# Conditioned layer: convolution and state-space mixer, top-k router, expert products

A Trainium2 kernel in raw Bass, and a series of changes to it. Each change is traced through the code, then its result is given.

The mixer modulates the transposed input, splits inputs and weights into a rounded high part and a low remainder, and multiplies them on the tensor engine as three products per contraction block. The sync engine streams weight units into the four slots of `raw` and condition units into the eight slots of `craw`; the scalar engine makes the high parts, gpsimd the low parts of the weights, and the vector engine those of the inputs; it also does convolutions, dt arithmetic, state updates and norms. Condition columns are summed on the vector engine, or multiplied directly on the tensor engine where `on_pe` selects them, and land in `bank[5]`. The router then computes queries and gates, and the experts accumulate gated products over all eight PSUM banks. Counting semaphores, one per kind of event or load slot, order the hand-overs between engines within each `nc.Block()`, and `link` orders dependent vector instructions.

## The inputs

The reference program's inputs, by name, type and shape:

~~~text
x: float32 [1, 512, 1024]
c: float32 [1, 1024]
w_cond: float32 [1, 1024, 6144]
b_cond: float32 [1, 6144]
w_in: float32 [1, 1024, 5648]
sc_conv_w: float32 [1, 3, 1024]
ssm_conv_w: float32 [1, 4, 1536]
ssm_conv_b: float32 [1, 1536]
dt_bias: float32 [1, 16]
a_log: float32 [1, 16]
d_skip: float32 [1, 16]
sc_norm_w: float32 [1, 1024]
ssm_norm_w: float32 [1, 1024]
w_out: float32 [1, 2048, 1024]
ln1_g: float32 [1, 1024]
ln1_b: float32 [1, 1024]
w_query: float32 [1, 1024, 2048]
sub_keys1: float32 [1, 8, 128, 128]
sub_keys2: float32 [1, 8, 128, 128]
expert_u: float32 [1, 16384, 1024]
expert_v: float32 [1, 16384, 1024]
ln2_g: float32 [1, 1024]
ln2_b: float32 [1, 1024]
~~~

## The kernel

This version passes the check below. Parts that the changes do not touch are left out, as marked.

~~~python
from contextlib import ExitStack
import concourse.bass as bass
from concourse import mybir
F32 = mybir.dt.float32
F32R = mybir.dt.float32r
U32 = mybir.dt.uint32
ALU = mybir.AluOpType
ACT = mybir.ActivationFunctionType
AX_X = mybir.AxisListType.X
P = 128
T, D = 512, 1024
TT, KD = T // P, D // P
HD = 64
SH = 16
NG = 2
HPG = SH // NG
GW = HPG * HD
KX = 12
NSC = 8
K_SC, K_SSM = 3, 4
HEADS, TOPK, NKEYS = 8, 16, 128
PICKS = HEADS * TOPK
LN_EPS, RMS_EPS = 1e-5, 1e-6
ALPHA = 2.0 ** 0.25
FLOOR = -3.0e38
RAW = 4
CSLOTS = 8
def mixer(nc, a, x_tm, cond, ident, eps_tile):
    with ExitStack() as ctx:
        def sb(name, shape, dt=F32):
            return ctx.enter_context(nc.sbuf_tensor(name, shape, dt))
        def sem(name):
            return ctx.enter_context(nc.semaphore(name))
        bank = [ctx.enter_context(nc.psum_tensor(f"mix_bank{i}", [P, 512], F32)) for i in range(8)]
# ... lines 35 to 76 left out
        with nc.sbuf_tensor("decay", [P, SH, P], F32) as decay:
            pass
        yhi = sb("ymix_hi", [P, 2, T], F32R)
        ylo = sb("ymix_lo", [P, 2, T], F32R)
        xT = x_tm[:, :, :].rearrange("p c d -> p (c d)").rearrange("p (k t) -> p k t", t=T)
        loaded = [sem(f"w_loaded{i}") for i in range(RAW)]
        c_loaded = [sem(f"cond_loaded{i}") for i in range(CSLOTS)]
        s = {n: sem("m_" + n) for n in (
            "xT_in", "x_in", "wdt_in", "c_in", "par_in", "consts", "pads_zero", "cact", "cond_sum", "cond_mm",
            "cond_out", "u1", "u1hi", "u1lo", "hi", "lo", "unit", "wdt_hi", "wdt_lo", "xbc_copied", "conv_done",
            "xbc_act", "dt_rows", "dt_copied", "dt_mm", "dt_x", "dt_exp", "dt_w", "dt_ln", "adt", "z_out", "cum_mm", "cums", "ecums",
            "c_copied", "h_used", "ysc", "ysq", "mean_mm", "mean_out", "rstd", "ysc_norm", "xtr_mm", "x_copied",
            "xdt", "xde", "xskip", "row_mm", "seg", "dexp", "cb_mm", "btm", "cbm", "weights", "st_mm", "st_out",
            "yd_mm", "yo_mm", "yo_out", "y_gated", "ysum", "yln", "yrstd", "yn", "ytr_mm", "yT", "gate_mm", "gate",
            "yhi", "ylo", "tile_mm", "out", "chain")}
        XBC0, Z0, SC0 = 0, KX, KX + NG * 4
        OUT0 = SC0 + 3 * NSC
        UNITS = OUT0 + 16
        CA, CB = 16, 32
        CX = CB // 2
        def unit_dram(n):
            if n < Z0:
                return a["w_xbc"][n]
            if n < SC0:
                return a["w_z"][n - Z0]
            if n < OUT0:
                return a["w_sc"][n - SC0]
            return a["w_out"][n - OUT0]
        def cond_units_at(n):
            if n < KX:
                return range(CA + CX * n // KX, CA + CX * (n + 1) // KX)
            rest = CB - CX
            return range(CA + CX + rest * (n - KX) // (SC0 - KX), CA + CX + rest * (n - KX + 1) // (SC0 - KX))
        def on_pe(i):
            return i < CA and i % 3 == 1
        def sums(i):
            return sum(not on_pe(u) for u in range(i + 1))
        def cs(c):
            return slice(c * P, (c + 1) * P)
        def per_head(ap, c, g):
            return ap[:, c, g * HPG:(g + 1) * HPG].unsqueeze(2).to_broadcast([P, HPG, HD])
        def heads(ap):
            return ap.rearrange("p (h d) -> p h d", d=HD)
        with nc.Block() as block:
            @block.sync
            def _(sp):
                sp.dma_start(cact[:, 0, :], a["cT"]).then_inc(s["c_in"], 16)
                def load_cond(i):
                    if i >= CSLOTS:
                        sp.wait_ge(s["cond_mm"], i - CSLOTS + 1)
                    sp.dma_start(craw[:, i % CSLOTS, :], a["w_cond"][i].rearrange("p k n -> p (k n)"))\
                        .then_inc(c_loaded[i % CSLOTS], 16)
                for i in range(CA):
                    load_cond(i)
                    if i == CSLOTS - 1:
                        sp.dma_start(xT, a["xT"]).then_inc(s["xT_in"], 16)
                for n in range(UNITS):
                    if n >= RAW:
                        sp.wait_ge(s["lo"], n - RAW + 1)
                    sp.dma_start(raw[:, n % RAW, :], unit_dram(n).rearrange("p k n -> p (k n)"))\
                        .then_inc(loaded[n % RAW], 16)
                    if n < SC0:
                        for i in cond_units_at(n):
                            load_cond(i)
                    if n == SC0:
                        sp.wait_ge(s["u1lo"], KD)
                        sp.dma_start(x_tm[:, :, :], a["x"].rearrange("b (c p) d -> p (b c) d", p=P))\
                            .then_inc(s["x_in"], 16)
            @block.gpsimd
            def _(pool):
                pool.memset(ident[:, :], 0.0).then_inc(s["consts"], 1)
                pool.memset(tri[:, :], 1.0).then_inc(s["consts"], 1)
                pool.memset(ones[:, :], 1.0).then_inc(s["consts"], 1)
# ... lines 150 to 157 left out
                pool.affine_select(out=tri[:, :], in_=tri[:, :], compare_op=ALU.is_ge, fill=0.0, base=0,
                                   pattern=[[1, P]], channel_multiplier=-1).then_inc(s["consts"], 1)
                pool.wait_ge(s["wdt_hi"], 1)
                pool.tensor_tensor(wdtlo[:, :, :], wdt[:, :, :], wdthi[:, :, :].bitcast(F32), ALU.subtract)\
                    .then_inc(s["wdt_lo"], 1)
                def split_lo(n):
                    pool.wait_ge(s["hi"], n + 1)
                    if n >= 2:
                        pool.wait_ge(s["unit"], n - 1)
                    pool.tensor_tensor(wlo[:, n % 2, :], raw[:, n % RAW, :], whi[:, n % 2, :].bitcast(F32),
                                       ALU.subtract).then_inc(s["lo"], 1)
                def leaving(c):
                    pool.wait_ge(s["ecums"], 1)
                    pool.wait_ge(s["xdt"], NG * c + NG)
                    if c:
                        pool.wait_ge(s["st_mm"], NG * c)
                    for g in range(NG):
                        pool.tensor_tensor(heads(xde[:, g * GW:(g + 1) * GW]), heads(xdt[:, g * GW:(g + 1) * GW]),
                                           per_head(ecums[:, 2], c, g), ALU.mult).then_inc(s["xde"], 1)
                def skip(c):
                    for g in range(NG):
# ... lines 179 to 197 left out
            def _(act):
# ... lines 199 to 206 left out
                act.dma_start(wdt[:, :, :], a["w_dt"]).then_inc(s["wdt_in"], 16)
                act.wait_ge(s["c_in"], 16)
                act.activation(cact[:, 1, :], cact[:, 0, :], ACT.Silu).then_inc(s["cact"], 1)
                act.wait_ge(s["wdt_in"], 16)
                act.activation(wdthi[:, :, :], wdt[:, :, :], ACT.Copy).then_inc(s["wdt_hi"], 1)
                act.wait_ge(s["par_in"], 16 * 9)
                def split_hi(n):
                    if n >= UNITS:
                        return
                    act.wait_ge(loaded[n % RAW], 16 * (n // RAW + 1))
                    if n >= 2:
                        act.wait_ge(s["unit"], n - 1)
                    act.activation(whi[:, n % 2, :], raw[:, n % RAW, :], ACT.Copy).then_inc(s["hi"], 1)
                split_hi(0)
                split_hi(1)
                for k in range(KD):
                    act.wait_ge(s["u1"], k + 1)
                    act.activation(u1hi[:, k, :], xT[:, k, :], ACT.Copy).then_inc(s["u1hi"], 1)
                def conv_silu(m):
                    act.wait_ge(s["conv_done"], m + 1)
                    act.activation(xbcT[:, m, :], conv[:, m % 2, :], ACT.Silu, bias=ssb[:, m:m + 1])\
                        .then_inc(s["xbc_act"], 1)
                act.wait_ge(s["pads_zero"], 1)
                for m in range(KX):
                    split_hi(XBC0 + m + 1) if m else None
                    act.wait_ge(s["unit"], XBC0 + m + 1)
                    if m >= 2:
                        act.wait_ge(s["conv_done"], m - 1)
                    act.activation(pad[:, m % 2, K_SSM - 1:], bank[m % 4][:, :], ACT.Copy).then_inc(s["xbc_copied"], 1)
                    if m:
                        conv_silu(m - 1)
                split_hi(Z0 + 1)
                act.wait_ge(s["dt_rows"], 1)
                act.activation(x_c[0:SH, 0:T], bank[4][0:SH, :], ACT.Copy).then_inc(s["dt_copied"], 1)
                conv_silu(KX - 1)
                for n in range(Z0, SC0):
                    if n > Z0:
                        split_hi(n + 1)
                    if (n - Z0) % 4 == 3:
                        half = (n - Z0) // 4
                        act.wait_ge(s["unit"], n + 1)
                        if n == SC0 - 1:
                            split_hi(SC0 + 1)
                        for c in range(TT):
                            act.activation(zs[:, c, half * 512:(half + 1) * 512], bank[c][:, :], ACT.Silu)\
                                .then_inc(s["z_out"], 1)
                act.wait_ge(s["dt_x"], 2)
                act.activation(dtb[:, 2], dtb[:, 1], ACT.Exp).then_inc(s["dt_exp"], 1)
                act.activation(dtb[:, 7, 0, :], rows[:, 1, :], ACT.Exp).then_inc(s["dt_exp"], 1)
                act.wait_ge(s["dt_w"], 1)
                act.activation(dtb[:, 4], dtb[:, 3], ACT.Ln).then_inc(s["dt_ln"], 1)
                eps_rms = eps_tile[:, 0:1]
                def sc_rstd(j):
                    act.wait_ge(s["mean_mm"], j + 1)
                    if j:
                        act.wait_ge(s["ysc_norm"], j)
                    act.activation(rs[:, :], bank[5][:, :], ACT.Ln, bias=eps_rms).then_inc(s["mean_out"], 1)
                    act.wait_ge(s["mean_out"], j + 1)
                    act.activation(rs[:, :], rs[:, :], ACT.Exp, scale=-0.5).then_inc(s["rstd"], 1)
                def chunk_copies(c):
# ... lines 267 to 274 left out
                    if c:
                        act.wait_ge(s["st_mm"], NG * c)
                    act.activation(btm[:, :], bank[5][:, 0:NG * P], ACT.Copy).then_inc(s["btm"], 1)
                def decays(c):
                    for q in range(4):
# ... lines 280 to 294 left out
                for j in range(NSC):
# ... lines 296 to 302 left out
                    if j:
                        act.wait_ge(s["h_used"], j)
                    act.activation(csb[:, :], bank[0][:, :], ACT.Copy).then_inc(s["c_copied"], 1)
                    if j:
                        sc_rstd(j - 1)
# ... lines 308 to 315 left out
                    if j == 0:
                        act.wait_ge(s["cums"], 2)
                        act.activation(ecums[:, :, :, :], cums[:, :, :, :], ACT.Exp).then_inc(s["ecums"], 1)
                    if j % 2 == 0:
                        chunk_copies(j // 2)
                for h in range(2):
                    act.wait_ge(s["gate_mm"], h + 1)
                    act.activation(state[:, h * 512:(h + 1) * 512], bank[6 + h][:, :], ACT.Copy)\
                        .then_inc(s["gate"], 1)
                def split_y(k):
                    if k >= NSC:
                        act.wait_ge(s["yT"], NG * TT)
                    act.wait_ge(s["ysc_norm"], min(k + 1, NSC))
                    if k >= 2:
                        act.wait_ge(s["unit"], OUT0 + k - 1)
                    act.activation(yhi[:, k % 2, :], ymixT[:, k, :], ACT.Copy).then_inc(s["yhi"], 1)
                split_y(0)
                sc_rstd(NSC - 1)
                split_y(1)
                for k in range(2, 16):
                    split_hi(OUT0 + k)
                    split_y(k)
            @block.vector
            def _(dve):
                links = [0]
                def link(ins):
                    links[0] += 1
                    ins.then_inc(s["chain"], 1)
                    dve.wait_ge(s["chain"], links[0])
                link(dve.memset(eps_tile[:, 0:1], RMS_EPS))
                link(dve.memset(eps_tile[:, 1:2], LN_EPS))
                dve.memset(pad[:, :, 0:K_SSM - 1], 0.0).then_inc(s["pads_zero"], 1)
                dve.wait_ge(s["cact"], 1)
                def sum_cond(i):
                    if on_pe(i):
                        return
                    dve.wait_ge(c_loaded[i % CSLOTS], 16 * (i // CSLOTS + 1))
                    if i >= CSLOTS:
                        dve.wait_ge(s["cond_mm"], i - CSLOTS + 1)
                    o = csum[:, i % CSLOTS, :]
                    link(dve.tensor_scalar(o, craw[:, i % CSLOTS, 0:P], cact[:, 1, 0:1], None, ALU.mult))
                    for k in range(1, KD):
                        ins = dve.scalar_tensor_tensor(out=o, in0=craw[:, i % CSLOTS, k * P:(k + 1) * P],
                                                       scalar=cact[:, 1, k:k + 1], in1=o, op0=ALU.mult, op1=ALU.add)
                        if k < KD - 1:
                            link(ins)
                    ins.then_inc(s["cond_sum"], 1)
                for i in range(CA):
                    sum_cond(i)
                dve.wait_ge(s["par_in"], 16 * 9)
                dve.wait_ge(s["cond_mm"], CA)
                dve.tensor_tensor(cond[:, 0:CA], bank[5][:, 0:CA], bcond[:, 0:CA], ALU.add).then_inc(s["cond_out"], 1)
                dve.wait_ge(s["cond_out"], 1)
                link(dve.tensor_scalar(cond[:, 8:16], cond[:, 8:16], 1.0, None, ALU.add))
                dve.wait_ge(s["xT_in"], 16)
                def u1_lo(k):
                    dve.wait_ge(s["u1hi"], k + 1)
                    dve.tensor_tensor(u1lo[:, k, :], xT[:, k, :], u1hi[:, k, :].bitcast(F32), ALU.subtract)\
                        .then_inc(s["u1lo"], 1)
                for k in range(KD):
                    dve.tensor_scalar(xT[:, k, :], xT[:, k, :], cond[:, 8 + k:9 + k], cond[:, k:k + 1],
# ... lines 377 to 380 left out
                for m in range(KX):
# ... lines 382 to 384 left out
                    if m >= 2:
                        dve.wait_ge(s["xbc_act"], m - 1)
                    o = conv[:, m % 2, :]
                    link(dve.tensor_scalar(o, pad[:, m % 2, 0:T], ssw[:, m, 0:1], None, ALU.mult))
                    for k in range(1, K_SSM):
                        ins = dve.scalar_tensor_tensor(out=o, in0=pad[:, m % 2, k:k + T], scalar=ssw[:, m, k:k + 1],
                                                       in1=o, op0=ALU.mult, op1=ALU.add)
                        if k < K_SSM - 1:
                            link(ins)
                    ins.then_inc(s["conv_done"], 1)
                dve.wait_ge(s["dt_mm"], 1)
                link(dve.tensor_tensor(dtb[:, 0], bank[6][:, 0:TT * SH].rearrange("p (c h) -> p c h", h=SH),
                                       rows[:, 0:1, :].to_broadcast([P, TT, SH]), ALU.add))
                dve.tensor_scalar(dtb[:, 5], dtb[:, 0], -1.0, None, ALU.mult).then_inc(s["dt_x"], 1)
                dve.wait_ge(s["dt_x"], 1)
                dve.tensor_tensor(dtb[:, 1], dtb[:, 0], dtb[:, 5], ALU.min).then_inc(s["dt_x"], 1)
                for n in range(Z0, SC0):
                    for i in cond_units_at(n):
                        sum_cond(i)
                dve.wait_ge(s["cond_mm"], CA + CB)
                dve.tensor_tensor(cond[:, CA:48], bank[5][:, CA:48], bcond[:, CA:48], ALU.add).then_inc(s["cond_out"], 1)
                dve.wait_ge(s["cond_out"], 2)
                for lo in (16, 32, 40):
                    dve.tensor_scalar(cond[:, lo:lo + 8], cond[:, lo:lo + 8], 1.0, None, ALU.add)\
                        .then_inc(s["cond_out"], 1)
                dve.wait_ge(s["dt_exp"], 2)
                dve.tensor_scalar(dtb[:, 3], dtb[:, 2], 1.0, None, ALU.add).then_inc(s["dt_w"], 1)
                dve.wait_ge(s["dt_w"], 1)
                link(dve.tensor_scalar(dtb[:, 5], dtb[:, 3], -1.0, None, ALU.add))
                link(dve.tensor_tensor(dtb[:, 6], dtb[:, 2], dtb[:, 5], ALU.subtract))
# ... lines 415 to 417 left out
                link(dve.tensor_tensor(dtb[:, 6], dtb[:, 6], dtb[:, 5], ALU.add))
                dve.wait_ge(s["dt_ln"], 1)
                link(dve.tensor_tensor(dt[:, :, :], dtb[:, 4], dtb[:, 6], ALU.add))
                link(dve.tensor_tensor(dtb[:, 5], dt[:, :, :], dtb[:, 7, 0:1, :].to_broadcast([P, TT, SH]), ALU.mult))
                dve.tensor_scalar(adt[:, :, :], dtb[:, 5], -1.0, None, ALU.mult).then_inc(s["adt"], 1)
                dve.wait_ge(s["cum_mm"], 2)
                dve.tensor_copy(cums[:, 0:2, :, :], bank[7][:, 0:2 * TT * SH]
                                .rearrange("p (r c h) -> p r c h", r=2, h=SH)).then_inc(s["cums"], 1)
                dve.wait_ge(s["cums"], 1)
                dve.tensor_tensor(cums[:, 2], cums[:, 1], cums[:, 0], ALU.subtract).then_inc(s["cums"], 1)
                def sc_conv(j):
                    n = SC0 + 3 * j
# ... lines 430 to 442 left out
                def sc_out(j):
                    dve.wait_ge(s["unit"], SC0 + 3 * j + 3)
                    dve.tensor_tensor(ymixT[:, j, :], bank[2][:, :], conv[:, j % 2, :], ALU.mult)\
                        .then_inc(s["ysc"], 1)
                def sc_norm(j):
                    dve.wait_ge(s["rstd"], j + 1)
                    dve.scalar_tensor_tensor(out=ymixT[:, j, :], in0=ymixT[:, j, :], scalar=scn[:, j:j + 1],
                                             in1=rs[:, :], op0=ALU.mult, op1=ALU.mult).then_inc(s["ysc_norm"], 1)
# ... lines 451 to 490 left out
                def part2(c):
                    if c < TT - 1:
                        state_update(c, 0)
                    if c:
                        dve.wait_ge(s["ytr_mm"], NG * c)
                        for g in range(NG):
                            dve.wait_ge(s["yo_mm"], NG * (c - 1) + g + 1)
                            dve.tensor_tensor(heads(y[:, g * GW:(g + 1) * GW]), heads(bank[6 + g][:, :]),
                                              per_head(ecums[:, 0], c, g), ALU.mult).then_inc(s["yo_out"], 1)
                        dve.wait_ge(s["yo_out"], NG * c)
                        for g in range(NG):
# ... lines 502 to 511 left out
                    if c < TT - 1:
                        state_update(c, 1)
                def chunk_norm(c):
                    dve.wait_ge(s["yrstd"], c + 1)
                    link(dve.tensor_scalar(y[:, 0:GW], y[:, 0:GW], ssum[:, 1, 0:1], None, ALU.mult))
                    dve.tensor_scalar(y[:, GW:D], y[:, GW:D], ssum[:, 1, 1:2], None, ALU.mult).then_inc(s["yn"], 1)
                def part3(c):
                    for g in range(NG):
                        dve.wait_ge(s["ytr_mm"], NG * c + g + 1)
                        dve.tensor_tensor(ymixT[:, 8 + 4 * g:12 + 4 * g, cs(c)],
                                          bank[3 + g][:, :].rearrange("p (j t) -> p j t", t=P),
                                          ssn[:, 4 * g:4 * g + 4].unsqueeze(2).to_broadcast([P, 4, P]), ALU.mult)\
                            .then_inc(s["yT"], 1)
                for j in range(NSC):
# ... lines 526 to 535 left out
                    sc_out(j)
                    if j % 2 == 0:
                        part1(j // 2)
                def split_y(k):
                    dve.wait_ge(s["yhi"], k + 1)
                    if k >= 2:
                        dve.wait_ge(s["unit"], OUT0 + k - 1)
                    dve.tensor_tensor(ylo[:, k % 2, :], ymixT[:, k, :], yhi[:, k % 2, :].bitcast(F32), ALU.subtract)\
                        .then_inc(s["ylo"], 1)
                chunk_norm(TT - 1)
                split_y(0)
                part3(TT - 1)
                sc_norm(NSC - 1)
                for k in range(1, 16):
                    split_y(k)
                dve.wait_ge(s["x_in"], 16)
                dve.wait_ge(s["gate"], 2)
                for c in range(TT):
                    dve.wait_ge(s["tile_mm"], c + 1)
                    for h in range(2):
                        hs = slice(h * 512, (h + 1) * 512)
                        link(dve.tensor_tensor(y[:, hs], bank[2 * c + h][:, :], state[:, hs], ALU.mult))
                    xs = x_tm[:, c, :]
                    dve.scalar_tensor_tensor(out=xs, in0=xs, scalar=ALPHA, in1=y[:, :], op0=ALU.mult, op1=ALU.add)\
# ... lines 560 to 562 left out
            def _(pe):
                pe.wait_ge(s["consts"], 8)
                def cond_column(i):
                    if on_pe(i):
                        pe.wait_ge(c_loaded[i % CSLOTS], 16 * (i // CSLOTS + 1))
                        for k in range(KD):
                            ins = pe.matmul(bank[5][:, i:i + 1], craw[:, i % CSLOTS, k * P:(k + 1) * P],
                                            cact[:, 1, k:k + 1], start=(k == 0), stop=(k == KD - 1))
                        ins.then_inc(s["cond_mm"], 1)
                        return
                    pe.wait_ge(s["cond_sum"], sums(i))
                    pe.matmul(bank[5][:, i:i + 1], csum[:, i % CSLOTS, :], ones[:, 0:1], start=True, stop=True)\
                        .then_inc(s["cond_mm"], 1)
                def channel_unit(n, b, each_k=None):
                    pe.wait_ge(s["lo"], n + 1)
                    for k in range(KD):
                        ks = slice(k * P, (k + 1) * P)
# ... lines 580 to 585 left out
                    ins.then_inc(s["unit"], 1)
                pe.wait_ge(s["cact"], 1)
                for i in range(CA):
                    cond_column(i)
                for m in range(KX):
                    if m >= 4:
                        pe.wait_ge(s["xbc_copied"], m - 3)
                    channel_unit(XBC0 + m, m % 4, (lambda k: pe.wait_ge(s["u1lo"], k + 1)) if m == 0 else None)
                    if m == 0:
                        pe.wait_ge(s["cond_out"], 1)
                    else:
                        for i in cond_units_at(XBC0 + m - 1):
                            cond_column(i)
                pe.wait_ge(s["wdt_lo"], 1)
                for k in range(KD):
                    for left, right in ((wdthi, u1hi), (wdthi, u1lo), (wdtlo, u1hi)):
                        ins = pe.matmul(bank[4][0:SH, :], left[:, k, :], right[:, k, :],
                                        start=(k == 0 and left is wdthi and right is u1hi),
                                        stop=(k == KD - 1 and left is wdtlo))
                ins.then_inc(s["dt_rows"], 1)
                for n in range(Z0, SC0):
                    q = (n - Z0) % 4
                    pe.wait_ge(s["lo"], n + 1)
                    for c in range(TT):
                        if q == 0:
                            if n == Z0:
                                pe.wait_ge(s["xbc_copied"], KX - 3 + c)
                            else:
                                pe.wait_ge(s["z_out"], c + 1)
                        for k in range(2):
                            kk = 2 * q + k
                            for left, right in ((u1hi, whi), (u1hi, wlo), (u1lo, whi)):
                                ins = pe.matmul(bank[c][:, :], left[:, kk, cs(c)],
                                                right[:, n % 2, k * 512:(k + 1) * 512],
                                                start=(kk == 0 and left is u1hi and right is whi),
                                                stop=(kk == KD - 1 and left is u1lo))
                    ins.then_inc(s["unit"], 1)
                    if n == Z0:
                        pe.wait_ge(s["dt_copied"], 1)
                        for c in range(TT):
                            ins = pe.transpose(bank[6][:, c * SH:(c + 1) * SH], x_c[0:SH, cs(c)], ident[0:SH, 0:SH])
                        ins.then_inc(s["dt_mm"], 1)
                    for i in cond_units_at(n - 1):
                        cond_column(i)
                def sc_mean(j):
                    pe.wait_ge(s["ysq"], j + 1)
                    if j % 2 == 0:
                        pe.wait_ge(s["btm"], j // 2 + 1)
                        pe.wait_ge(s["cbm"], j // 2 + 1)
                    elif j < NSC - 1:
                        pe.wait_ge(s["st_out"], NG * (j // 2) + NG)
                    pe.matmul(bank[5][:, :], grp[:, :], ysq[:, :], start=True, stop=True).then_inc(s["mean_mm"], 1)
                def sc_unit(j, r, free):
                    if j:
                        pe.wait_ge(s[free], j)
                    else:
                        pe.wait_ge(s["z_out"], TT + r + 1)
                    channel_unit(SC0 + 3 * j + r, r)
                def row_sums(c, q):
# ... lines 645 to 673 left out
                def chunk_state(c, g):
                    pe.matmul(bank[5][:, :], btm[:, g * P:(g + 1) * P], xde[:, g * GW:(g + 1) * GW],
                              start=True, stop=True).then_inc(s["st_mm"], 1)
                def part2(c):
# ... lines 678 to 695 left out
                    if c < TT - 1:
                        pe.wait_ge(s["st_out"], NG * c + 1)
                        chunk_state(c, 1)
                def part3(c):
                    pe.wait_ge(s["yn"], c + 1)
                    for g in range(NG):
                        for j in range(4):
                            k = 4 * g + j
                            ins = pe.transpose(bank[3 + g][:, j * P:(j + 1) * P], y[:, k * P:(k + 1) * P], ident[:, :])
                        ins.then_inc(s["ytr_mm"], 1)
# ... lines 706 to 716 left out
                for j in range(NSC):
# ... lines 718 to 720 left out
                    if j == 0:
                        pe.wait_ge(s["adt"], 1)
                        for r, m in enumerate((tri, ones)):
                            pe.matmul(bank[7][:, r * TT * SH:(r + 1) * TT * SH], m[:, :],
                                      adt[:, :, :].rearrange("p c h -> p (c h)"), start=True, stop=True)\
                                .then_inc(s["cum_mm"], 1)
                    elif j % 2 == 0:
                        part3(j // 2 - 1)
                    sc_unit(j, 1, "h_used")
                    if j == 0:
                        pe.wait_ge(s["cums"], 1)
                    if j % 2:
                        part2(j // 2)
# ... lines 734 to 743 left out
                sc_mean(NSC - 1)
                pe.wait_ge(s["lo"], OUT0 + 1)
                pe.wait_ge(s["ylo"], 1)
                out_unit(0, 0)
# ... lines 748 to 751 left out
                out_unit(0, 1)
                pe.wait_ge(s["mean_out"], NSC)
                out_unit(0, 2).then_inc(s["unit"], 1)
                for k in range(1, 16):
                    pe.wait_ge(s["lo"], OUT0 + k + 1)
                    pe.wait_ge(s["ylo"], k + 1)
                    for c in range(TT):
# ... lines 759 to 763 left out
def wait(eng, sem, value):
    if not (isinstance(value, int) and value <= 0):
        eng.wait_ge(sem, value)
UNROLL = 8
TOK = 8
GT = 32
QCH = 2 * HEADS
PLAIN = NKEYS - T // TOK
def router(nc, a, x_tm, cond, ident, eps_tile, h_dram, g_dram):
    with ExitStack() as ctx:
        def sb(name, shape, dt=F32):
            return ctx.enter_context(nc.sbuf_tensor(name, shape, dt))
        def sem(name):
            return ctx.enter_context(nc.semaphore(name))
        bank = [ctx.enter_context(nc.psum_tensor(f"rt_bank{i}", [P, 512], F32)) for i in range(8)]
# ... lines 779 to 803 left out
        with nc.sbuf_tensor("ln_rows", [P, 2, D], F32) as lnr, nc.sbuf_tensor("u2_plain", [P, 2, T], F32) as u2f:
            pass
        with nc.sbuf_tensor("queries_T", [P, QCH, T], F32) as qT:
# ... lines 807 to 815 left out
        def chunk_dram(n):
            return a["w_query"][n] if isinstance(n, int) and n < QCH else a["u_T"][n - QCH]
# ... lines 818 to 827 left out
        with nc.Block() as block:
            @block.sync
            def _(sp):
                for r, name in enumerate(("ln1_g", "ln1_b")):
                    sp.dma_start(lnr[:, r, :], a[name][0, :].partition_broadcast(P)).then_inc(s["rows_in"], 16)
                sp.dma_start(keys[:, :, :], a["keysT"]).then_inc(s["keys_in"], 16)
                def load(n, u, g):
                    slot = (n if isinstance(n, int) else u) % 4
                    wait(sp, s["lo"], n - 3)
                    sp.dma_start(raw[:, slot, :], chunk_dram(n).rearrange("p k e -> p (k e)"))\
                        .then_inc(loaded[slot], 16)
                each_chunk(sp, load)
                g_chunks(sp, load)
            @block.gpsimd
            def _(pool):
                pool.iota(iota[:, :], [[1, NKEYS]], base=0, channel_multiplier=0,
                          allow_small_or_imprecise_dtypes=True).then_inc(s["iota"], 1)
                def split_lo(n, u, g):
                    slot = (n if isinstance(n, int) else u) % 4
                    pool.wait_ge(s["hi"], n + 1)
                    wait(pool, s["h_mm"], n - 1)
                    pool.tensor_tensor(wlo[:, slot % 2, :], raw[:, slot, :], whi[:, slot % 2, :].bitcast(F32),
                                       ALU.subtract).then_inc(s["lo"], 1)
                each_chunk(pool, split_lo)
                g_chunks(pool, split_lo)
            @block.scalar
            def _(act):
# ... lines 855 to 860 left out
                for k in range(KD):
# ... lines 862 to 865 left out
                    act.wait_ge(s["u2f"], k + 1)
                    act.activation(u2hi[:, k, :], u2f[:, k % 2, :], ACT.Copy).then_inc(s["hi_u2"], 1)
                def split_hi(n, u, g):
                    slot = (n if isinstance(n, int) else u) % 4
                    act.wait_ge(loaded[slot], (n // 4) * 16 + 16 if isinstance(n, int) else (n + (4 - slot)) * 4)
                    wait(act, s["h_mm"], n - 1)
                    act.activation(whi[:, slot % 2, :], raw[:, slot, :], ACT.Copy).then_inc(s["hi"], 1)
                def query_out(n):
                    act.wait_ge(s["h_mm"], n + 1)
                    if n == 0:
                        act.wait_ge(s["lo_u2"], KD)
                    act.activation(qT[:, n, :], bank[n % 2][:, :], ACT.Copy).then_inc(s["h_act"], 1)
                def gelu_out(n, u, g):
                    act.wait_ge(s["h_mm"], n + 1)
# ... lines 880 to 922 left out
            def _(dve):
                links = [0]
                def link(ins, base=0):
                    links[0] += 1
                    ins.then_inc(s["chain"], 1)
                    dve.wait_ge(s["chain"], base + links[0])
# ... lines 929 to 968 left out
                STEPS = 1 + 4 + 1 + 1 + 4 + 1 + 1 + 3 * 2
# ... lines 970 to 1080 left out
def experts(nc, a, x_tm, cond, ident, eps_tile, h_dram, g_dram, out):
    with ExitStack() as ctx:
        def sb(name, shape, dt=F32):
            return ctx.enter_context(nc.sbuf_tensor(name, shape, dt))
        def sem(name):
            return ctx.enter_context(nc.semaphore(name))
        bank = [ctx.enter_context(nc.psum_tensor(f"ex_bank{i}", [P, 512], F32)) for i in range(8)]
# ... lines 1088 to 1116 left out
            def _(sp):
                def load(n, u):
                    if u % 4 == 0:
                        wait(sp, s["act"], n - 4)
                        half = u // 4
                        sp.dma_start(hin[:, half, :, :], h_dram[bass.ds(n, 4)].rearrange("i p t -> p i t"))\
                            .then_inc(h_in[half], 16)
                        sp.dma_start(gin[:, half, :, :, :],
                                     g_dram[:, :, bass.ds(n, 4), :].rearrange("b p i t -> p b i t"))\
                            .then_inc(g_in[half], 16)
                    wait(sp, s["v_lo"], n - 3)
                    sp.dma_start(vraw[:, u % 4, :], a["v"][n]).then_inc(v_in[u % 4], 16)
                each(sp, load)
                for r, name in enumerate(("ln2_g", "ln2_b")):
                    sp.dma_start(lnr[:, r, :], a[name][0, :].partition_broadcast(P)).then_inc(s["rows_in"], 16)
                for c in range(TT):
                    sp.wait_ge(s["y"], c + 1)
                    sp.dma_start(out[0, c * P:(c + 1) * P, :], x_tm[:, c, :]).then_inc(s["stored"], 16)
                sp.wait_ge(s["stored"], 16 * TT)
            @block.gpsimd
            def _(pool):
                pool.memset(zero[:, :], 0.0).then_inc(s["zero"], 1)
                def split_v_lo(n, u):
                    pool.wait_ge(s["v_hi"], n + 1)
                    wait(pool, s["mm"], n - 1)
                    pool.tensor_tensor(vlo[:, u % 2, :], vraw[:, u % 4, :], vhi[:, u % 2, :].bitcast(F32),
                                       ALU.subtract).then_inc(s["v_lo"], 1)
                each(pool, split_v_lo)
            @block.scalar
            def _(act):
                for h in range(2):
                    act.wait_ge(s["gate_mm"], h + 1)
                    act.activation(gate[:, h * 512:(h + 1) * 512], bank[h][:, :], ACT.Copy).then_inc(s["gate"], 1)
                def split_hi(n, u):
                    act.wait_ge(v_in[u % 4], (n - u + 4 * (u // 4 + 1)) * 4)
                    wait(act, s["mm"], n - 1)
                    act.activation(vhi[:, u % 2, :], vraw[:, u % 4, :], ACT.Copy).then_inc(s["v_hi"], 1)
                    act.wait_ge(s["act"], n + 1)
                    act.activation(ahi[:, u % 2, :], act_f[:, u % 2, :], ACT.Copy).then_inc(s["a_hi"], 1)
                each(act, split_hi)
                for c in range(TT):
                    act.wait_ge(s["stats"], c + 1)
                    act.activation(lrs[:, c:c + 1], lmv[:, c, 1:2], ACT.Ln, bias=eps_tile[:, 1:2])\
                        .then_inc(s["ln_ln"], 1)
                    act.wait_ge(s["ln_ln"], c + 1)
                    act.activation(lrs[:, c:c + 1], lrs[:, c:c + 1], ACT.Exp, scale=-0.5).then_inc(s["ln_rstd"], 1)
            @block.vector
            def _(dve):
                def gated(n, u):
                    half, i = u // 4, u % 4
                    if i == 0:
                        dve.wait_ge(h_in[half], n * 2 + (16 - 2 * u))
                        dve.wait_ge(g_in[half], n * 2 + (16 - 2 * u))
                    dve.tensor_tensor(act_f[:, u % 2, :].rearrange("p (b t) -> p b t", t=GT),
                                      hin[:, half, i, :].rearrange("p (b t) -> p b t", t=GT),
                                      gin[:, half, :, i, :], ALU.mult).then_inc(s["act"], 1)
                    dve.wait_ge(s["a_hi"], n + 1)
                    wait(dve, s["mm"], n - 1)
                    dve.tensor_tensor(alo[:, u % 2, :], act_f[:, u % 2, :], ahi[:, u % 2, :].bitcast(F32),
                                      ALU.subtract).then_inc(s["a_lo"], 1)
                    dve.wait_ge(s["a_lo"], n + 1)
                each(dve, gated)
                links = [0]
                def link(ins):
                    links[0] += 1
                    ins.then_inc(s["chain"], 1)
                    dve.wait_ge(s["chain"], links[0])
                dve.wait_ge(s["end"], 1)
                dve.wait_ge(s["gate"], 2)
                dve.wait_ge(s["rows_in"], 32)
                for c in range(TT):
                    xs = x_tm[:, c, :]
                    for h in range(2):
                        hs = slice(h * 512, (h + 1) * 512)
                        link(dve.tensor_tensor(t[:, c % 2, hs], bank[2 * c + h][:, :], gate[:, hs], ALU.mult))
                    link(dve.scalar_tensor_tensor(out=xs, in0=xs, scalar=ALPHA, in1=t[:, c % 2, :], op0=ALU.mult,
                                                  op1=ALU.add))
                    for h in range(2):
                        ins = dve.bn_stats(lst[:, c, h, :], x_tm[:, c, h * 512:(h + 1) * 512])
                    link(ins)
                    dve.bn_aggr(lmv[:, c, :], lst[:, c, :, :]).then_inc(s["stats"], 1)
                    dve.wait_ge(s["ln_rstd"], c + 1)
                    link(dve.tensor_scalar(xs, xs, lmv[:, c, 0:1], lrs[:, c:c + 1], ALU.subtract, ALU.mult))
                    link(dve.tensor_tensor(xs, xs, lnr[:, 0, :], ALU.mult))
                    dve.tensor_tensor(xs, xs, lnr[:, 1, :], ALU.add).then_inc(s["y"], 1)
            @block.tensor
            def _(pe):
                for m in range(KD):
                    ins = pe.matmul(bank[m // 4][:, (m % 4) * P:(m % 4 + 1) * P],
                                    cond[:, 40 + m:41 + m].to_broadcast([P, P]), ident[:, :], start=True, stop=True)
                    if m % 4 == 3:
                        ins.then_inc(s["gate_mm"], 1)
                pe.wait_ge(s["zero"], 1)
                pe.wait_ge(s["gate"], 2)
                for b in range(8):
                    pe.matmul(bank[b][:, :], zero[:, 0:P], zero[:, :], start=True, stop=False)
                def products(n, u):
                    w = u % 2
                    pe.wait_ge(s["v_lo"], n + 1)
                    pe.wait_ge(s["a_lo"], n + 1)
                    for c in range(TT):
                        ts = slice(c * P, (c + 1) * P)
                        for left, right in ((ahi, vhi), (ahi, vlo), (alo, vhi)):
                            for h in range(2):
                                ins = pe.matmul(bank[2 * c + h][:, :], left[:, w, ts],
                                                right[:, w, h * 512:(h + 1) * 512], start=False, stop=False)
                    ins.then_inc(s["mm"], 1)
                each(pe, products)
                for b in range(8):
                    ins = pe.matmul(bank[b][:, :], zero[:, 0:P], zero[:, :], start=False, stop=True)
                ins.then_inc(s["end"], 1)
def layer(nc, a, out):
    h_dram = nc.dram_tensor("h_dram", (NKEYS, NKEYS, T), F32, kind="Internal").ap()
    g_dram = nc.dram_tensor("g_dram", (T // GT, NKEYS, NKEYS, GT), F32, kind="Internal").ap()
    with ExitStack() as ctx:
        def sb(name, shape):
            return ctx.enter_context(nc.sbuf_tensor(name, shape, F32))
# ... lines 1234 to 1241 left out
    def blocks(w, n):
        return w.reshape(KD, P, n, -1).transpose(2, 1, 0, 3)
    def columns(v):
        return v.reshape(-1, P).T
# ... lines 1246 to 1265 left out
def kernel(**inputs):
# ... lines 1267 to 1271 left out
    a = {n: nc.dram_tensor("in_" + n, v.shape, F32, kind="ExternalInput").ap() for n, v in arrays.items()}
    out = nc.dram_tensor("out", (1, T, D), F32, kind="ExternalOutput").ap()
# ... lines 1274 to 1277 left out
~~~

## The check

Each version is built for the chip and then run in the instruction-level simulator with its race detector on. The run must end, and the outputs must be finite and agree with the reference within bounds. A version can fail by a data race (a PSUM bank conflict among them), a semaphore race, a deadlock, NaN or inf, wrong values, a read of memory that it has not written, or a refusal by the build. The simulator fills memory that was never written with NaN and refuses most reads of bytes that still belong to an earlier tile.

## Change 1, to the kernel above

~~~diff
--- before.py
+++ after.py
@@ -620,11 +620,6 @@
                                                 start=(kk == 0 and left is u1hi and right is whi),
                                                 stop=(kk == KD - 1 and left is u1lo))
                     ins.then_inc(s["unit"], 1)
-                    if n == Z0:
-                        pe.wait_ge(s["dt_copied"], 1)
-                        for c in range(TT):
-                            ins = pe.transpose(bank[6][:, c * SH:(c + 1) * SH], x_c[0:SH, cs(c)], ident[0:SH, 0:SH])
-                        ins.then_inc(s["dt_mm"], 1)
                     for i in cond_units_at(n - 1):
                         cond_column(i)
                 def sc_mean(j):
~~~

The change removes the tensor engine's transposes of `x_c` into `bank[6]`, together with the wait on `s["dt_copied"]` before them and the increment of `s["dt_mm"]` after them. Two things are to be checked: whether `s["dt_mm"]` still reaches the value the vector engine waits for, and whether `bank[6][:, 0:TT * SH]` is written with the dt values before the vector engine reads it.

`dve.wait_ge(s["dt_mm"], 1)` stands after the vector engine's convolution loop. The deleted `ins.then_inc(s["dt_mm"], 1)` was where that semaphore rose. It stays at 0 against a wait for 1, so the vector engine stops there.

The dt sums stand in `bank[4][0:SH, :]`, heads on partitions, and the scalar engine copies them to `x_c`. The deleted transposes were the step from `x_c` to the 64 columns of `bank[6]`, so the addition would find no dt there. That is a second fault, but it lies behind the wait that never passes.

The stop spreads. Condition units 32 to 47 are summed only in `for n in range(Z0, SC0):` after that wait. Units 0 to 31, less 1, 4, 7, 10 and 13 that `on_pe` selects, give `cond_sum` 27. At n = 13 the tensor engine calls `cond_column(32)`, which waits for `sums(32)` = 28. It halts with 32 columns finished, and the sync engine's `load_cond(40)` waits for `cond_mm` 33. The run cannot end.

Verdict: it deadlocks.

Result: the version deadlocked.

~~~text
DeadlockException: Deadlock detected!
simulate(): machine quiescent with 48 timeline(s) still parked — deadlock:
  core 0 I-157: parked on SemWait { wait: SyncWait { sync_type: semaphore, id: 121, ant_name: Some("m_cond_mm"), wait_mode: sem_ge_imm, wait_value: Some(33), wait_reg: None }, receive_overhead_ns: 0 }
  core 0 I-1617: parked on SemWait { wait: SyncWait { sync_type: semaphore, id: 136, ant_name: Some("m_dt_mm"), wait_mode: sem_ge_imm, wait_value: Some(1), wait_reg: None }, receive_overhead_ns: 7 }
  core 0 I-1619: parked on DeviceAcquire { device: Engine { engine: DVE, component: WAIT_STAGE }, role: OTHER, parts: DeviceParts { mask: 65535, mode: 0 } }
  core 0 I-1621: parked on DeviceAcquire { device: Engine { engine: DVE, component: WAIT_STAGE }, role: OTHER, parts: DeviceParts { mask: 65535, mode: 0 } }
[cut]
~~~

## Change 2, to the kernel above

~~~diff
--- before.py
+++ after.py
@@ -84,7 +84,7 @@
         s = {n: sem("m_" + n) for n in (
             "xT_in", "x_in", "wdt_in", "c_in", "par_in", "consts", "pads_zero", "cact", "cond_sum", "cond_mm",
             "cond_out", "u1", "u1hi", "u1lo", "hi", "lo", "unit", "wdt_hi", "wdt_lo", "xbc_copied", "conv_done",
-            "xbc_act", "dt_rows", "dt_copied", "dt_mm", "dt_x", "dt_exp", "dt_w", "dt_ln", "adt", "z_out", "cum_mm", "cums", "ecums",
+            "xbc_act", "dt_mm", "dt_x", "dt_exp", "dt_w", "dt_ln", "adt", "z_out", "cum_mm", "cums", "ecums",
             "c_copied", "h_used", "ysc", "ysq", "mean_mm", "mean_out", "rstd", "ysc_norm", "xtr_mm", "x_copied",
             "xdt", "xde", "xskip", "row_mm", "seg", "dexp", "cb_mm", "btm", "cbm", "weights", "st_mm", "st_out",
             "yd_mm", "yo_mm", "yo_out", "y_gated", "ysum", "yln", "yrstd", "yn", "ytr_mm", "yT", "gate_mm", "gate",
@@ -236,8 +236,6 @@
                     if m:
                         conv_silu(m - 1)
                 split_hi(Z0 + 1)
-                act.wait_ge(s["dt_rows"], 1)
-                act.activation(x_c[0:SH, 0:T], bank[4][0:SH, :], ACT.Copy).then_inc(s["dt_copied"], 1)
                 conv_silu(KX - 1)
                 for n in range(Z0, SC0):
                     if n > Z0:
@@ -393,7 +391,7 @@
                             link(ins)
                     ins.then_inc(s["conv_done"], 1)
                 dve.wait_ge(s["dt_mm"], 1)
-                link(dve.tensor_tensor(dtb[:, 0], bank[6][:, 0:TT * SH].rearrange("p (c h) -> p c h", h=SH),
+                link(dve.tensor_tensor(dtb[:, 0], bank[4][:, 0:TT * SH].rearrange("p (c h) -> p c h", h=SH),
                                        rows[:, 0:1, :].to_broadcast([P, TT, SH]), ALU.add))
                 dve.tensor_scalar(dtb[:, 5], dtb[:, 0], -1.0, None, ALU.mult).then_inc(s["dt_x"], 1)
                 dve.wait_ge(s["dt_x"], 1)
@@ -597,12 +595,13 @@
                         for i in cond_units_at(XBC0 + m - 1):
                             cond_column(i)
                 pe.wait_ge(s["wdt_lo"], 1)
-                for k in range(KD):
-                    for left, right in ((wdthi, u1hi), (wdthi, u1lo), (wdtlo, u1hi)):
-                        ins = pe.matmul(bank[4][0:SH, :], left[:, k, :], right[:, k, :],
-                                        start=(k == 0 and left is wdthi and right is u1hi),
-                                        stop=(k == KD - 1 and left is wdtlo))
-                ins.then_inc(s["dt_rows"], 1)
+                for c in range(TT):
+                    for k in range(KD):
+                        for left, right in ((u1hi, wdthi), (u1hi, wdtlo), (u1lo, wdthi)):
+                            ins = pe.matmul(bank[4][:, c * SH:(c + 1) * SH], left[:, k, cs(c)], right[:, k, :],
+                                            start=(k == 0 and right is wdthi and left is u1hi),
+                                            stop=(k == KD - 1 and left is u1lo))
+                ins.then_inc(s["dt_mm"], 1)
                 for n in range(Z0, SC0):
                     q = (n - Z0) % 4
                     pe.wait_ge(s["lo"], n + 1)
@@ -620,11 +619,6 @@
                                                 start=(kk == 0 and left is u1hi and right is whi),
                                                 stop=(kk == KD - 1 and left is u1lo))
                     ins.then_inc(s["unit"], 1)
-                    if n == Z0:
-                        pe.wait_ge(s["dt_copied"], 1)
-                        for c in range(TT):
-                            ins = pe.transpose(bank[6][:, c * SH:(c + 1) * SH], x_c[0:SH, cs(c)], ident[0:SH, 0:SH])
-                        ins.then_inc(s["dt_mm"], 1)
                     for i in cond_units_at(n - 1):
                         cond_column(i)
                 def sc_mean(j):
~~~

The change computes the dt products with tokens on the partitions, straight into column slices of `bank[4]`, and drops the copy to `x_c` and the transposes into `bank[6]`. Two things are to be checked: whether each of the TT accumulation groups in `bank[4]` keeps its sums when the next group starts, and whether `bank[4]` is left unwritten from `s["dt_mm"]` until the vector engine has read it.

For each `c` the tensor engine issues 8 × 3 = 24 matmuls into the 16 columns `bank[4][:, c * SH:(c + 1) * SH]`. `start` is true only on the first and `stop` only on the last, and `c` is the outer loop, so a group is complete before the next starts. The Trainium skill, "PSUM — Partial Sum Buffer", states that a starting matmul clears the bank's written bits and leaves its data. Later groups address other columns, so all four sums stay. `u1hi[:, k, cs(c)]` as stationary operand puts 128 tokens on the partitions, as the vector read expects.

`dt_mm` rises on the last of the 96 matmuls, and matmuls complete in program order (the Trainium skill, "TensorE: Matmul & The Clock Gate"), so 1 covers every group. Next come units 12 and 13 into `bank[0]` to `bank[3]` and columns 30 and 31 into `bank[5]`. Then `cond_column(32)` waits for `cond_sum` 28. `sum_cond(32)` follows the read, and `link` holds the vector engine until that read has completed. `bank[4]` stays unwritten meanwhile.

Verdict: it passes the check.

Result: the version passed the check.

## Change 3, to the kernel above

~~~diff
--- before.py
+++ after.py
@@ -393,7 +393,7 @@
                             link(ins)
                     ins.then_inc(s["conv_done"], 1)
                 dve.wait_ge(s["dt_mm"], 1)
-                link(dve.tensor_tensor(dtb[:, 0], bank[6][:, 0:TT * SH].rearrange("p (c h) -> p c h", h=SH),
+                link(dve.tensor_tensor(dtb[:, 0], bank[4][:, 0:TT * SH].rearrange("p (c h) -> p c h", h=SH),
                                        rows[:, 0:1, :].to_broadcast([P, TT, SH]), ALU.add))
                 dve.tensor_scalar(dtb[:, 5], dtb[:, 0], -1.0, None, ALU.mult).then_inc(s["dt_x"], 1)
                 dve.wait_ge(s["dt_x"], 1)
~~~

The change makes the vector engine's first dt addition read `bank[4]` instead of `bank[6]`, leaving the copy to `x_c` and the transposes in place. Two things are to be checked: whether `bank[4][:, 0:TT * SH]` holds dt values with tokens on all P partitions, and whether the vector engine's read of `bank[4]` is ordered before the tensor engine's next write there.

The dt loop writes `bank[4][0:SH, :]`: the stationary operand `left[:, k, :]` has SH = 16 columns, so 24 matmuls fill partitions 0 to 15 over 512 token columns. Earlier tensor-engine writes went to the four banks of `m % 4` and, in `cond_column`, to `bank[5]`. On the rest of a written quadrant a matmul leaves the data untouched, as the Trainium skill says in "PSUM — Partial Sum Buffer", and partitions 32 to 127 are not addressed.

The new read takes `bank[4][:, 0:TT * SH]`, 64 columns on all 128 partitions, of which 112 partitions were never written. The 16 written rows hold one head each over tokens 0 to 63, so they too are in the wrong layout; the transposed values stand unread in `bank[6]`.

As to order, after `dt_mm` the tensor engine writes `bank[5]` and `bank[0]` to `bank[3]` until `cond_column(32)` waits for `cond_sum` 28, raised by `sum_cond(32)` after the read. The second place holds, yet the read itself covers uninitialised PSUM.

Verdict: it reads memory that it has not written, or goes out of bounds.

Result: the version read memory that it had not written, or went out of bounds.

~~~text
RuntimeError: Attempt to read data for psum tensor mix_bank4 (id: 5) accessed memory that's partially uninitialized
~~~
